# A change to a kernel

A Trainium2 kernel in Tile for eight cores. Each change is traced through the code before it is run; then its result is given, and at the end why.

## The inputs

From the reference program:

~~~python
D_MODEL = 1024
BATCH = 1
SEQ = 1024
DEPTH = 2
HEAD_DIM = 64
M_HEADS = 4
M_DIM = 64
CONV_WIDTH = 4
CHUNK = 128
S_HEADS = 8
S_KV_HEADS = 2
WINDOW = 128
D_HEADS = 4
D_QK = 32
D_V = 64
Q_BLOCK = 128
ROPE_THETA = 10000.0
D_FF = 4 * D_MODEL
EPS = 1e-6
M_WIDTH = M_HEADS * M_DIM
S_WIDTH = S_HEADS * HEAD_DIM
S_KV_WIDTH = S_KV_HEADS * HEAD_DIM
D_QK_WIDTH = D_HEADS * 2 * D_QK
D_WIDTH = D_HEADS * D_V
MIX_WIDTH = M_WIDTH + S_WIDTH + D_WIDTH
SPLIT_SIZES = (M_WIDTH, M_WIDTH, M_WIDTH, M_WIDTH, M_HEADS, M_HEADS,
               S_WIDTH, S_KV_WIDTH, S_KV_WIDTH,
               D_QK_WIDTH, D_QK_WIDTH, D_WIDTH)
IN_WIDTH = sum(SPLIT_SIZES)
kernel_name = 'hybrid_mlstm_swa_diffattn_block'
_drawn_inputs = setup_float32
def setup_float32(seed: int = 0) -> dict:
    key = jax.random.key(0)
    ks = jax.random.split(key, 21)
    f32 = jnp.float32
    def nrm(k, shape, scale):
        return jax.random.normal(k, shape, f32) * scale
    def gain(k, shape):
        return 1.0 + 0.02 * jax.random.normal(k, shape, f32)
    return {
        'x': jax.random.normal(ks[0], (BATCH, SEQ, D_MODEL), f32),
        'w_in': nrm(ks[1], (DEPTH, D_MODEL, IN_WIDTH), D_MODEL ** -0.5),
        'conv_w': nrm(ks[2], (DEPTH, CONV_WIDTH, 2 * M_WIDTH), CONV_WIDTH ** -0.5),
        'conv_b': nrm(ks[3], (DEPTH, 2 * M_WIDTH), 0.01),
        'i_bias': nrm(ks[4], (DEPTH, M_HEADS), 0.1),
        'f_bias': 3.0 + nrm(ks[5], (DEPTH, M_HEADS), 0.5),
        'm_norm_g': gain(ks[6], (DEPTH, M_WIDTH)),
        'sinks': nrm(ks[7], (DEPTH, S_HEADS), 0.5),
        'lam_q1': nrm(ks[8], (DEPTH, D_QK), 0.1),
        'lam_k1': nrm(ks[9], (DEPTH, D_QK), 0.1),
        'lam_q2': nrm(ks[10], (DEPTH, D_QK), 0.1),
        'lam_k2': nrm(ks[11], (DEPTH, D_QK), 0.1),
        'sub_g': gain(ks[12], (DEPTH, D_V)),
        'w_out': nrm(ks[13], (DEPTH, MIX_WIDTH, D_MODEL), MIX_WIDTH ** -0.5),
        'w_up': nrm(ks[14], (DEPTH, D_MODEL, D_FF), D_MODEL ** -0.5),
        'w_down': nrm(ks[15], (DEPTH, D_FF, D_MODEL), D_FF ** -0.5),
        'g_pre_mix': gain(ks[16], (DEPTH, D_MODEL)),
        'g_post_mix': gain(ks[17], (DEPTH, D_MODEL)),
        'g_pre_mlp': gain(ks[18], (DEPTH, D_MODEL)),
        'g_post_mlp': gain(ks[19], (DEPTH, D_MODEL)),
    }
def setup_float32(seed=0):
    import zlib
    import numpy as np
    out = dict(_drawn_inputs(seed))
    spreads = {}
    factors = {'conv_b': 8.0,
     'i_bias': 64.0,
     'm_norm_g': 15.801,
     'sinks': 34.022,
     'sub_g': 13.056,
     'g_post_mix': 2.798,
     'g_pre_mlp': 3.265,
     'g_post_mlp': 3.481}
    for name, (base, spread) in spreads.items():
        noise = np.random.default_rng([zlib.crc32(name.encode()), seed]).standard_normal(out[name].shape)
        drawn = base * np.exp(spread * noise) if base else spread * noise
        out[name] = __import__('jax').numpy.asarray(drawn.astype(out[name].dtype))
    for name, factor in factors.items():
        out[name] = (out[name] * factor).astype(out[name].dtype)
    return out
def setup_inputs():
    return {k: jnp.asarray(v).astype(jnp.bfloat16) for k, v in setup_float32(0).items()}
~~~

## The kernel

This version passes the check below. Parts that the changes do not touch are left out, as marked.

~~~python
import math
from contextlib import ExitStack
import numpy as np
import ml_dtypes
import concourse.bass as bass
import concourse.tile as tile
from concourse import mybir
from concourse.replica_groups import get_cc_xor_peer_info
F32 = mybir.dt.float32
BF = mybir.dt.bfloat16
ACT = mybir.ActivationFunctionType
OP = mybir.AluOpType
AX = mybir.AxisListType
# ... lines 14 to 20 left out
def _tables():
# ... lines 22 to 24 left out
    for d, sc in ((64, 64**-0.5), (64, 1.0), (32, 32**-0.5), (32, 1.0)):
# ... lines 26 to 49 left out
    ctab = np.zeros((8, 4, 24), np.float32)
# ... lines 51 to 67 left out
def kernel(tc, ins, outs):
    nc = tc.nc
    PE, V, S, G = nc.tensor, nc.vector, nc.scalar, nc.gpsimd
    tabs = {k: nc.inline_tensor(v, name=k) for k, v in _tables().items()}
    pid = nc.partition_id()
    with ExitStack() as es:
        cp = es.enter_context(tc.sbuf_pool(name="const", bufs=1))
        wp = es.enter_context(tc.sbuf_pool(name="wts", bufs=10))
        sp = es.enter_context(tc.sbuf_pool(name="work", bufs=1))
# ... lines 77 to 79 left out
        def ps(shape, dt=F32, name="s"):
            return pp.tile(shape, dt, tag="s", name=name, bufs=6)
        def acc(shape, name="acc"):
            return pp.tile(shape, F32, tag="acc", name=name, bufs=2)
# ... lines 84 to 93 left out
        S.dma_start(out=vrow[0:16, :], in_=ins["g_pre_mix"].rearrange("l (a b) -> (l a) b", b=128))
        S.dma_start(out=vrow[16:32, :], in_=ins["g_pre_mlp"].rearrange("l (a b) -> (l a) b", b=128))
        S.dma_start(out=vrow[32:64, :], in_=ins["conv_w"].rearrange("l j (a b) -> (l j a) b", b=128))
        flight = []
        gate = []
        def after(d, what):
            tc.add_manual_dep(d.ins, what.ins.name, mybir.DependencyInfo(mybir.DependencyClass.Sync, mybir.DependencyReason.DATA), reason="load order")
# ... lines 101 to 129 left out
        nc.sync.dma_start(out=xhb[:], in_=x_in[0, bass.ds((pid * 128 + 1021) % 1024, 3), :])
        ctab = load(nc.sync, "ctab", [4, 24], F32, tabs["t_ctab"][bass.ds(pid * 4, 4), :])
# ... lines 132 to 137 left out
        dqp = core2[:, 256:768].rearrange("p (m d) -> p m d", d=64)
        tri, mlt, shb = masks[:, 0:128], masks[:, 128:256], masks[0:64, 256:512]
        idfk = load(S, "idf", [128, 129], F32, tabs["t_idf"][:, :])
        idf, keep = idfk[:, 0:128], idfk[:, 128:129]
        cbr = load(G, "cbr", [1, 1024], BF, ins["conv_b"].rearrange("(o l) c -> o (l c)", o=1))
        gb = cp.tile([4, 4], BF, name="gb")
        G.dma_start(out=gb[:, 0:2], in_=ins["i_bias"].rearrange("l h -> h l"), allow_slow_non_contiguous=True)
        G.dma_start(out=gb[:, 2:4], in_=ins["f_bias"].rearrange("l h -> h l"), allow_slow_non_contiguous=True)
        blk = load(G, "blk", [4, 512], F32, tabs["t_blk"][:, :])
        def bload(q, name, n):
            return load(q, name + "_r", [128, DEPTH * n], BF, ins[name].rearrange("(o l) n -> o (l n)", o=1).to_broadcast([128, DEPTH * n]))
        sinks = bload(G, "sinks", 8)
        lamv = [bload(G, n, 32) for n in ("lam_q1", "lam_k1", "lam_q2", "lam_k2")]
        wffn = {0: [], 1: []}
        def fill():
            for l in range(DEPTH):
                for key in ("A", "B", "E", "C", "D", "O0", "O1"):
# ... lines 155 to 160 left out
        filler = fill()
        ones4 = cp.tile([4, 128], F32, name="ones4")
        V.memset(ones4[:], 1.0)
# ... lines 164 to 169 left out
        one1 = cp.tile([128, 1], F32, name="one1")
        V.memset(one1[:], 1.0)
        hT = cp.tile([128, 8, 136], BF, name="hT")
        gath = cp.tile([128, 8, PW], BF, name="gath")
        gath2 = cp.tile([64, 8, 134], F32, name="gath2")
# ... lines 175 to 178 left out
        G.tensor_copy(x[:], xb[:])
# ... lines 180 to 185 left out
        prevslot = (pid + 7) % 8
        def allgather(dst, src):
            with tc.collective(replica_groups=GROUPS, shared_outs=[dst], sems=1) as cc:
                (recv,) = cc.sems
                inc = cc.remote_dma_broadcast_einops(dst, src, remote_sem=recv, repeat="R p f -> S p R f")
                cc.wait_inc(recv, inc, acquire=[dst])
# ... lines 192 to 194 left out
        nsink = cp.tile([128, 16], F32, name="nsink")
        lam = cp.tile([128, 2], F32, name="lam")
        def raw_T(xa):
            out = []
            for hf in range(2):
                p = ps([128, 4, 128], BF, name="xT")
                for k in range(4):
                    PE.transpose(p[:, k, :], xa[:, (4 * hf + k) * 128:(4 * hf + k + 1) * 128], idb[:])
# ... lines 203 to 211 stand in the diff
            S.activation(junk[:], xa, ACT.Square, scale=1.0 / 32.0, accum_out=ss[:])
            S.activation(ss[:], ss[:], ACT.Ln, bias=epst[0:P, :])
            return ss
        def expo(src, e, name, P=128):
            r = s2.tile([P, 1], F32, name=name, padded_shape=[128, 1])
            S.activation(r[:], src[:], ACT.Exp, scale=e)
            return r
        def sig_tail(e):
            V.tensor_scalar(e, e, 1e18, None, OP.min)
            S.activation(e, e, ACT.Ln, bias=one1[:])
            S.activation(e, e, ACT.Exp, scale=-1.0)
        def rope_op(d0, d1, src, n, half, c0):
            cs = rope[:, c0:c0 + half].unsqueeze(1).to_broadcast([128, 2 * n, half])
            sn = rope[:, c0 + half:c0 + 2 * half].unsqueeze(1).to_broadcast([128, 2 * n, half])
            t1 = s2.tile([128, n, 2, half], BF, name="rt1", padded_shape=[128, 8, 2, 32])
            t2 = s2.tile([128, n, 2, half], BF, name="rt2", padded_shape=[128, 8, 2, 32])
            s3 = src.rearrange("p (n f) -> p n f", f=half)
            V.tensor_tensor(t1[:].rearrange("p n w f -> p (n w) f"), s3, cs, OP.mult)
            V.tensor_tensor(t2[:].rearrange("p n w f -> p (n w) f"), s3, sn, OP.mult)
            V.tensor_tensor(d0, t1[:, :, 0, :], t2[:, :, 1, :], OP.subtract)
            return V.tensor_tensor(d1, t1[:, :, 1, :], t2[:, :, 0, :], OP.add)
        def warm(n):
            p = ps([128, 512], name="warm")
            for _ in range(n):
# ... lines 236 to 238 left out
        b3 = blk[:].rearrange("p (h t) -> p h t", h=4)
        for l in range(DEPTH):
            W = wmix[l]
            xa = xbf
            warm(9 if l else 2)
            pt = raw_T(xa)
            if l == 0:
                pv = ps([128, 64], BF, name="pv")
# ... lines 247 to 250 left out
            gcol = vcol[:, l * 8:l * 8 + 8]
            gt_ = gain_T(pt, gcol, hT[:, :, 8:136])
# ... lines 253 to 257 left out
            def proj(w, rhs, out):
                for k in range(8):
                    PE.matmul(out, hT[:, k, 8:136], rhs(w, k), start=k == 0, stop=k == 7)
            pay = sp.tile([128, PW], BF, name="pay")
            pA = ps([128, 512])
            proj(W["A"], lambda w, k: w[:, k, :], pA[:])
            zA = sp.tile([128, 256], BF, name="zA")
            S.activation(zA[:], pA[:, 0:256], ACT.Identity, scale=r[:])
            V.memset(pay[:, PV0:PSK].rearrange("p (h d) -> p h d", d=65)[:, :, 64:65], 1.0)
            S.activation(pay[:, PV0:PSK].rearrange("p (h d) -> p h d", d=65)[:, :, 0:64], pA[:, 256:512].rearrange("p (h d) -> p h d", d=64), ACT.Identity, scale=r[:])
            rope_op(dkp[:, :, 0:16], dkp[:, :, 16:32], zA[:], 8, 16, 160)
            prb = ps([128, 128], name="prb")
# ... lines 270 to 273 left out
            if l:
                hpay = sp.tile([128, 8, 3], BF, name="hpay")
                V.tensor_tensor(hpay[:], hT[:, :, 133:136], rb[:, 128:131].unsqueeze(1).to_broadcast([128, 8, 3]), OP.mult)
                allgather(hgath[:], hpay[:].rearrange("p k t -> p (k t)"))
            pB = ps([128, 512])
            proj(W["B"], lambda w, k: w[:, k, :], pB[:])
            zB = sp.tile([128, 128], BF, name="zB")
            S.activation(zB[:], pB[:, 0:128], ACT.Identity, scale=r[:])
            skr = sp.tile([128, 2, 64], BF, name="skr")
            rope_op(skr[:, :, 0:32], skr[:, :, 32:64], zB[:], 2, 32, 64)
# ... lines 284 to 289 stand in the diff
                xsh = sp.tile([3, 1024], BF, name="xsh")
                rh = expo(lnh, -0.5, "rh", 3)
                V.tensor_scalar(xsh[:], xhb[:], rh[:], ctab[0:3, 16:17], OP.mult, OP.mult)
            ptk = ps([128, 5, 128], BF, name="ptk")
            for a in range(4):
                PE.transpose(ptk[:, a, :], dkp[:, 2 * a:2 * a + 2, :].rearrange("p m d -> p (m d)"), idb[:])
            PE.transpose(ptk[:, 4, :], skr[:].rearrange("p h d -> p (h d)"), idb[:])
            S.copy(pay[:, 0:512].rearrange("p (a b) -> p a b", a=4), ptk[:, 0:4, :])
            pk = V.tensor_copy(pay[:, PSK:PSV], ptk[:, 4, :])
            if l:
                with tc.issue_after(pk.ins):
                    pk = V.tensor_scalar(hT[:, :, 5:8], hgath[:, bass.ds(prevslot, 1), :].rearrange("p o (k t) -> p (o k) t", t=3), flag[:], None, OP.mult)
            ownk = sp.tile([128, 512], BF, name="ownk")
            S.activation(ownk[:], ptk[:, 0:4, :].rearrange("p a b -> p (a b)"), ACT.Identity, scale=keep)
            kk = sp.tile([128, 2, 128], BF, name="kk")
            V.tensor_copy(kk[:, 1, :], ptk[:, 4, :])
            allgather(gath[:], pay[:])
            seen = sp.tile([1, 1], BF, name="seen")
            gate.append(G.tensor_copy(seen[:], gath[0:1, 0, 0:1]))
            if l == 0:
                sug = bload(nc.sync, "sub_g", 64)
# ... lines 311 to 319 stand in the diff
                    PE.matmul(pg[:, g, :], W["E"][:, k, 4 * g:4 * g + 4], hT[:, k, 8:136], start=k == 0, stop=k == 7)
            if l == 0:
                with tc.issue_after(dv0.ins):
                    V.tensor_copy(gbf[:], gb[:])
            gz = sp.tile([4, 2, 128], F32, name="gz")
            with tc.issue_after(pk.ins):
                V.tensor_tensor(gz[:], pg[:], rb[0:4, 3:131].unsqueeze(1).to_broadcast([4, 2, 128]), OP.mult)
            iz = sp.tile([4, 128], F32, name="iz")
            V.tensor_scalar(iz[:], gz[:, 0, :], gbf[:, l:l + 1], None, OP.add)
            fz = sp.tile([4, 128], F32, name="fz")
            fzi = V.tensor_scalar(fz[:], gz[:, 1, :], gbf[:, 2 + l:3 + l], None, OP.add)
            fa = sp.tile([4, 128], F32, name="fa")
            S.activation(fa[:], fz[:], ACT.Abs)
            S.activation(fa[:], fa[:], ACT.Exp, scale=-1.0)
            S.activation(fa[:], fa[:], ACT.Ln, bias=one1[0:4, :])
            pE = ps([128, 512], name="pE")
            proj(W["E"], lambda w, k: w[:, k, 8:520].rearrange("p (g i d) -> p i g d", g=2, i=4), pE[:])
            zE = sp.tile([128, 512], BF, name="zE")
            S.activation(zE[:], pE[:], ACT.Identity, scale=r[:])
            if l == 0:
                pth = ps([128, 8, 4], BF, name="pth")
                for k in range(8):
                    PE.transpose(pth[:, k, 0:3], xsh[:, k * 128:(k + 1) * 128], idb[0:3, 0:3])
                V.tensor_tensor(hT[:, :, 5:8], pth[:, :, 0:3], gcol.unsqueeze(2).to_broadcast([128, 8, 3]), OP.mult)
# ... lines 344 to 346 left out
            with tc.issue_after(cui.ins) if l else ExitStack():
              (G if l else V).tensor_tensor(diag[:], idb[:].unsqueeze(1).to_broadcast([128, 16, 128]), vcolb[:, 16 * l:16 * l + 16].unsqueeze(2).to_broadcast([128, 16, 128]), OP.mult)
            for half in range(2):
                pC = ps([128, 2, 256], name="pC")
                for i in range(2):
                    for k in range(8):
                        PE.matmul(pC[:, i, 0:131], W["C"][:, k, (2 * half + i) * 128:(2 * half + i + 1) * 128], hT[:, k, 5:136], start=k == 0, stop=k == 7)
                with tc.issue_after(fzi.ins):
                  zcv = V.tensor_tensor(zc[:, 2 * half:2 * half + 2, 0:131], pC[:, :, 0:131], rb[:].unsqueeze(1).to_broadcast([128, 2, 131]), OP.mult)
            sqp = sp.tile([128, 8, 64], BF, name="sqp")
            with tc.issue_after(zcv.ins):
                rsq = rope_op(sqp[:, :, 0:32], sqp[:, :, 32:64], zE[:], 8, 32, 0)
            lf = sp.tile([4, 128], F32, name="lf")
            with tc.issue_after(rsq.ins):
                V.scalar_tensor_tensor(lf[:], fz[:], 0.0, fa[:], OP.min, OP.subtract)
            bb = sp.tile([4, 128], F32, name="bb")
            V.tensor_tensor_scan(bb[:], ones4[:], lf[:], 0.0, OP.mult, OP.add)
            aa = sp.tile([4, 128], F32, name="aa")
            V.tensor_tensor(aa[:], iz[:], bb[:], OP.subtract)
            Mp = sp.tile([4, 128], BF, name="Mp")
            V.tensor_tensor_scan(Mp[:], ones4[:], aa[:], -3e38, OP.mult, OP.max)
            nb = sp.tile([4, 128], F32, name="nb")
            S.mul(nb[:], bb[:], -1.0)
            bdM = sp.tile([4, 4, 128], BF, name="bdM", tag="n2")
            V.scalar_tensor_tensor(bdM[:], b3, -1.0, Mp[:].unsqueeze(1).to_broadcast([4, 4, 128]), OP.mult, OP.mult)
            pc = ps([128, 4, 128], name="pc")
            for a in range(4):
# ... lines 374 to 382 stand in the diff
            pts = ps([128, 4, 128], BF, name="pts")
            for i in range(4):
                PE.transpose(pts[:, i, :], sqp[:, 2 * i:2 * i + 2, :].rearrange("p g d -> p (g d)"), idb[:])
            S.copy(qz1[0:64, 0], ptd[0:64])
            S.copy(qz1[64:128, 1], ptd[64:128])
            q3 = V.tensor_copy(qzs[0:64, 0], pts[0:64])
            V.tensor_copy(qzs[64:128, 1], pts[64:128])
            ec = sp.tile([128, 4, 128], F32, name="ec", tag="m2")
            S.activation(ec[:], pc[:], ACT.Exp, scale=-1.0)
            clamp = V.tensor_scalar(ec[:], ec[:], 1e18, None, OP.min)
            S.activation(ec[:], ec[:], ACT.Ln, bias=one1[:])
            S.activation(ec[:], ec[:], ACT.Exp, scale=-1.0)
            prev = sp.tile([128, 128], BF, name="prev")
            with tc.issue_after(clamp.ins):
                V.tensor_copy(kk[:, 0, :], gath[:, bass.ds(prevslot, 1), PSK:PSV].rearrange("p o f -> p (o f)"))
                nsx = V.tensor_copy(prev[:], gath[:, bass.ds(prevslot, 1), PSV:PW].rearrange("p o f -> p (o f)"))
            if l == 0:
                with tc.issue_after(rsq.ins):
# ... lines 401 to 404 left out
            def sw_s(u):
                g = u // 2
                p = ps([128, 2, 256], name="swS")
                for w in range(2):
                    PE.matmul(p[:, w, :], qzs[:, g, 2 * (u % 2) + w, :], kk[:].rearrange("p b k -> p (b k)"), start=w == 0, stop=False)
                PE.matmul(p[:], idb[:], swam.unsqueeze(1).to_broadcast([128, 2, 256]), start=False, stop=True)
                h = slice(2 * u, 2 * u + 2)
                V.tensor_reduce(smx[:, h], p[:], AX.X, OP.max)
                V.scalar_tensor_tensor(smx[:, h], smx[:, h], -1.0, nsink[:, l * 8 + 2 * u:l * 8 + 2 * u + 2], OP.mult, OP.min)
                Pp = s2.tile([128, 2, 256], BF, name="Pp")
                for w in range(2):
                    S.activation(Pp[:, w, :], p[:, w, :], ACT.Exp, bias=smx[:, 2 * u + w:2 * u + w + 1], accum_out=sden[:, 2 * u + w:2 * u + w + 1])
                swP[u] = Pp
            def sw_t(u):
                p = ps([128, 4, 128], BF, name="swT")
                for w in range(2):
                    for b in range(2):
                        PE.transpose(p[:, 2 * w + b, :], swP[u][:, w, b * 128:(b + 1) * 128], idb[:])
                PT = sp.tile([128, 4, 128], BF, name="PTs", bufs=4)
                (S.copy if u % 2 else V.tensor_copy)(PT[:], p[:])
                swT[u] = PT
            def sw_pv(u):
                g = u // 2
                for w in range(2):
                    h = 2 * u + w
                    PE.matmul(pSo[:, h, :], swT[u][:, 2 * w, :], prev[:, g * 64:64 + g * 64], start=True, stop=False)
                    PE.matmul(pSo[:, h, :], swT[u][:, 2 * w + 1, :], pay[:, PSV + g * 64:PSV + 64 + g * 64], start=False, stop=True)
# ... lines 432 to 434 left out
            def p1(a, u):
                kc = slice(a * 128, (a + 1) * 128)
                b, hf = u // 2, u % 2
                q = qz1[:, b, a, :]
                p = ps([128, 512], name="p1")
                if hf == 0:
                    PE.matmul(p[:], q, gath[:, 0:4, kc], start=True, stop=True)
                else:
                    PE.matmul(p[:, 0:384], q, gath[:, 4:7, kc], start=True, stop=True)
                    PE.matmul(p[:, 384:512], q, ownk[:, kc], start=True, stop=False)
                    PE.matmul(p[:, 384:512], idb[:], tri, start=False, stop=True)
                red = V.tensor_reduce(dmx[:, a, b, hf:hf + 1], p[:], AX.X, OP.max, negate=True)
                if u == 3:
                    V.tensor_tensor(dqp[:, 2 * a:2 * a + 2, 32:33], dmx[:, a, :, 0:1], dmx[:, a, :, 1:2], OP.min)
                return red
            def q2(a):
                p = ps([128, 128], BF, name="q2")
                PE.transpose(p[:], dqp[:, 2 * a:2 * a + 2, :].rearrange("p m d -> p (m d)"), idb[:])
                cp_ = V.tensor_copy if a == 3 else S.copy
                cp_(qz2[0:64, 0, a, :], p[0:64, :])
                cp_(qz2[64:128, 1, a, :], p[64:128, :])
            def p2(a, u):
                kc = slice(a * 128, (a + 1) * 128)
                p = ps([128, 2, 2, 128], name="p2")
                for jj in range(2):
                    j = 2 * u + jj
                    if j < 7:
                        PE.matmul(p[:, jj], gath[:, j, kc], qz2[:, :, a, :], start=True, stop=True)
                    else:
# ... lines 464 to 471 stand in the diff
                    for j in range(8):
                        src = gath[:, j, PV0 + a * 65:PV0 + (a + 1) * 65] if j < 7 else pay[:, PV0 + a * 65:PV0 + (a + 1) * 65]
                        PE.matmul(po[:, b, :], dPT[a, j // 2][:, j % 2, b, :], src, start=j == 0, stop=j == 7)
                rd = s2.tile([128, 2], F32, name="rd")
                V.reciprocal(rd[:], po[:, :, 64])
                o1 = s2.tile([128, 64], F32, name="o1")
                V.tensor_scalar(o1[:], po[:, 1, 0:64], rd[:, 1:2], lam[:, l:l + 1], OP.mult, OP.mult)
                V.scalar_tensor_tensor(oo[:, a, :], po[:, 0, 0:64], rd[:, 0:1], o1[:], OP.mult, OP.add)
                hj = s2.tile([128, 64], BF, name="hj")
                hs = s2.tile([128, 1], F32, name="hsd")
                S.activation(hj[:], oo[:, a, :], ACT.Square, scale=0.125, accum_out=hs[:])
                S.activation(hs[:], hs[:], ACT.Ln, bias=epst[:])
                S.activation(hs[:], hs[:], ACT.Exp, scale=-0.5)
                V.scalar_tensor_tensor(mix[:, 768 + a * 64:832 + a * 64], oo[:, a, :], hs[:], sug[:, 64 * l:64 * l + 64], OP.mult, OP.mult)
            mT = sp.tile([128, 8, 128], BF, name="mT", tag="m2")
            def mix_T(ks, eng):
                p = ps([128, 4, 128], BF, name="mTp")
                for i, k in enumerate(ks):
                    PE.transpose(p[:, i, :], mix[:, k * 128:(k + 1) * 128], idb[:])
                eng(mT[:, ks[0]:ks[-1] + 1, :], p[:, 0:len(ks), :])
            def outp(ks, hf, first=False, last=False):
                for k in ks:
                    PE.matmul(py[hf][:], mT[:, k, :], W["O0" if k < 4 else "O1"][:, k % 4, hf * 512:(hf + 1) * 512], start=first and k == ks[0], stop=last and k == ks[-1])
            if l == 0:
                pW = acc([128, 512], name="pW")
                PE.matmul(pW[:], onesb[:], bdM[:].rearrange("p h t -> p (h t)"), start=True, stop=False)
                PE.matmul(pW[:], idb[:], mlt.unsqueeze(1).to_broadcast([128, 4, 128]), start=False, stop=True)
                paT = ps([128, 4], name="paT")
# ... lines 500 to 502 left out
                Wt = sp.tile([128, 4, 128], F32, name="Wt")
                for h in range(4):
                    S.activation(Wt[:, h, :], pW[:, h * 128:(h + 1) * 128], ACT.Exp, bias=aT[:, h:h + 1])
            p1(0, 0); r01 = p1(0, 1)
            mqk = sp.tile([128, 4, 128], BF, name="mqk")
            with tc.issue_after(r01.ins):
                V.tensor_tensor(mqk[:, 2:4, :], pc[:, 2:4, :], ec[:, 2:4, :], OP.mult)
            V.scalar_tensor_tensor(mqk[:, 0:2, :], pc[:, 0:2, :], 0.125, ec[:, 0:2, :], OP.mult, OP.mult)
            sw_s(0); p1(0, 2); p1(0, 3); sw_s(1)
            if l:
                pW = acc([128, 512], name="pW")
                PE.matmul(pW[:], onesb[:], bdM[:].rearrange("p h t -> p (h t)"), start=True, stop=False)
                PE.matmul(pW[:], idb[:], mlt.unsqueeze(1).to_broadcast([128, 4, 128]), start=False, stop=True)
                paT = ps([128, 4], name="paT")
# ... lines 517 to 519 left out
                Wt = sp.tile([128, 4, 128], F32, name="Wt")
                for h in range(4):
                    S.activation(Wt[:, h, :], pW[:, h * 128:(h + 1) * 128], ACT.Exp, bias=aT[:, h:h + 1])
            mix = sp.tile([128, 1024], BF, name="mix", tag="n2")
            if l:
                pD = acc([128, 256], name="pD")
                proj(W["D"], lambda w, k: w[:, k, 0:256], pD[:])
                v1 = sp.tile([128, 4, 65], BF, name="v1")
                V.memset(v1[:, :, 64:65], 1.0)
                S.activation(v1[:, :, 0:64], pD[:].rearrange("p (h d) -> p h d", h=4), ACT.Identity, scale=r[:])
            if l:
                ptr = ps([128, 2, 128], BF, name="ptr")
                for i in range(2):
                    PE.transpose(ptr[:, i, :], mqk[:, 2 + i, :], idb[:])
                kr = sp.tile([128, 2, 128], BF, name="kr")
                S.copy(kr[:], ptr[:])
            p1(1, 0); r11 = p1(1, 1); q2(0)
            if l == 0:
              with tc.issue_after(r11.ins):
                for q in range(DEPTH):
                    ex = []
                    for k2 in range(2):
# ... lines 542 to 544 left out
                        V.tensor_reduce(su[:], pr[:], AX.X, OP.add)
                        e = s2.tile([128, 1], F32, name=f"lex{k2}")
                        S.activation(e[:], su[:], ACT.Exp)
                        ex.append(e)
                    li = 0.8 - 0.6 * math.exp(-0.3 * q)
                    V.scalar_tensor_tensor(lam[:, q:q + 1], ex[1][:], -li, ex[0][:], OP.add, OP.subtract)
                    V.tensor_scalar(sug[:, 64 * q:64 * q + 64], sug[:, 64 * q:64 * q + 64], 1.0 - li, None, OP.mult)
            if l == 0:
                pD = acc([128, 256], name="pD")
                proj(W["D"], lambda w, k: w[:, k, 0:256], pD[:])
                v1 = sp.tile([128, 4, 65], BF, name="v1")
                V.memset(v1[:, :, 64:65], 1.0)
                S.activation(v1[:, :, 0:64], pD[:].rearrange("p (h d) -> p h d", h=4), ACT.Identity, scale=r[:])
            if l == 0:
                ptr = ps([128, 2, 128], BF, name="ptr")
                for i in range(2):
# ... lines 561 to 637 stand in the diff
            V.tensor_copy(wb[:], pw[:])
            cu = sp.tile([64, 32, 65], BF, name="cu", tag="f4")
# ... lines 640 to 681 stand in the diff
                    PE.matmul(pI[:, i, :], mqk[64 * par:64 * par + 64, i, :], cst[64 * par:64 * par + 64, i, :], start=True, stop=True)
                V.tensor_tensor(num[:, par::2, :], pI[:], sc3[:, 1, par::2].unsqueeze(2).to_broadcast([128, 2, 65]), OP.mult)
# ... lines 684 to 695 stand in the diff
            S.activation(hs4[:], hs4[:], ACT.Exp, scale=-0.5)
# ... lines 697 to 711 stand in the diff
                for hf in range(2):
# ... lines 713 to 724 stand in the diff
                    V.tensor_tensor(rr[:], rr[:], cc[0][:], OP.mult)
                for hf in range(2):
                    o = slice(hf * 512, (hf + 1) * 512)
                    V.scalar_tensor_tensor(xbf[:, o], pgv[:, o], rr[:], xin[:, o], OP.mult, OP.add)
                def update(behind):
                    with tc.issue_after(behind.ins):
                        V.scalar_tensor_tensor(x[:], pgv[:], rr[:], xin[:], OP.mult, OP.add)
                return update
            xup = post(py, gpm[:, l * 1024:(l + 1) * 1024], x, None)
            warm(9)
            pt = raw_T(xbf)
            h2T = sp.tile([128, 8, 128], BF, name="h2T", tag="u2")
            xup(gain_T(pt, vcol[:, 16 + l * 8:24 + l * 8], h2T[:]))
            lnm = ln_ms(xbf[:], 128)
            cc = (expo(lnm, -1.0, "c1"), expo(lnm, -2.0, "c2"))
            us = {}
            def up(i):
                wu = wffn[l][i][0]
                pu = ps([128, 4, 128], name="pu")
# ... lines 744 to 750 left out
            def down(i):
                wd = wffn[l][i][1]
                for hf in range(2):
                    for f in range(4):
                        PE.matmul(py[hf][:], us[i][:, f, :], wd[:, f, hf * 512:(hf + 1) * 512], start=i == 0 and f == 0, stop=i == 7 and f == 3)
            while len(wffn[l]) < 8:
                next(filler)
            if l + 1 < DEPTH:
                while "D" not in wmix[l + 1]:
                    next(filler)
            py = [acc([128, 512], name="py") for _ in range(2)]
# ... lines 762 to 766 left out
            xup = post(py, gpf[:, l * 1024:(l + 1) * 1024], x, cc)
        out = outs[0][0]
        with tc.collective(replica_groups=GROUPS, shared_outs=[gath[:]], sems=2) as cc:
            lanes = {}
            for arm in tc.SwitchCoreId([mybir.EngineType.Pool]):
                rank, chip = arm.logical % 8, arm.logical - arm.logical % 8
                if rank == 0:
                    cc.wait_entry_barrier(synchronizes=[gath[:]])
                for hf in range(2):
                    o = slice(hf * 512, (hf + 1) * 512)
                    if rank:
                        to = get_cc_xor_peer_info(arm.logical, rank, node_id_4=arm.node_id_4)
                        cc.remote_dma(gath[:, rank, o], xbf[:, o], remote_sem=cc.sems[hf], pid=to.peer_pid, routing_id=to.peer_routing_id, dma_engine_mask=to.peer_dma_mask)
                    else:
                        n = sum(get_cc_xor_peer_info(chip + q, q, node_id_4=arm.node_id_4).peer_dma_mask.bit_count() for q in range(1, 8))
                        cc.wait_inc(cc.sems[hf], n, acquire=[gath[:, :, o]])
        nc.sync.dma_start(out=out[0:128, :], in_=xbf[:])
        for hf in range(2):
            o = slice(hf * 512, (hf + 1) * 512)
            nc.sync.dma_start(out=out[128:1024, o].rearrange("(r p) f -> p r f", p=128), in_=gath[:, 1:8, o])
~~~

## The check

Each version is built for the chip and then run in the instruction-level simulator with its race detector on. The run must end, and the outputs must be finite and agree with the reference within bounds. A version can fail by a data race, a semaphore race, a deadlock, NaN or inf, wrong values, a read of memory that it has not written, or a refusal by the build. The simulator fills memory that was never written with NaN and refuses most reads of bytes that still belong to an earlier tile. Tile gives a tile its slot at its first write; tiles of one tag take their slots in the order in which the code first writes them, while other ready work may be reordered; a deadlock over slots is found when the kernel is built.

## Change 1, to the kernel above

~~~diff
--- before.py
+++ after.py
@@ -203,9 +203,12 @@
                 out.append(p)
             return out
         def gain_T(pt, gcol, dst):
-            for k in range(4):
-                S.activation(dst[:, k], pt[0][:, k], ACT.Identity, scale=gcol[:, k:k + 1])
-            return V.tensor_tensor(dst[:, 4:8], pt[1][:], gcol[:, 4:8].unsqueeze(2).to_broadcast([128, 4, 128]), OP.mult)
+            for hf in range(2):
+                b = 4 * hf
+                for k in range(2):
+                    S.activation(dst[:, b + k], pt[hf][:, k], ACT.Identity, scale=gcol[:, b + k:b + k + 1])
+                last = V.tensor_tensor(dst[:, b + 2:b + 4], pt[hf][:, 2:4], gcol[:, b + 2:b + 4].unsqueeze(2).to_broadcast([128, 2, 128]), OP.mult)
+            return last
         def ln_ms(xa, P):
             junk = sp.tile([P, 1024], BF, name="junk", padded_shape=[128, 1024])
             ss = s2.tile([P, 1], F32, name="ss", padded_shape=[128, 1])
@@ -284,6 +287,9 @@
             S.activation(pay[:, PSV:PW], pB[:, 128:256], ACT.Identity, scale=r[:])
             zdq = sp.tile([128, 256], BF, name="zdq")
             zq_ = S.activation(zdq[:], pB[:, 256:512], ACT.Identity, scale=r[:])
+            if l:
+                rope_op(dqp[:, :, 0:16], dqp[:, :, 16:32], zdq[:], 8, 16, 128)
+                V.memset(dqp[:, :, 32:33], 0.0)
             if l == 0:
                 with tc.issue_after(zq_.ins):
                     lnh = ln_ms(xhb[:], 3)
@@ -311,9 +317,6 @@
                 mng = bload(nc.sync, "m_norm_g", 256)
             while "O1" not in W:
                 next(filler)
-            if l == 0:
-                gpm = bload(nc.sync, "g_post_mix", 1024)
-                gpf = bload(nc.sync, "g_post_mlp", 1024)
             pg = ps([4, 2, 128], name="pg")
             for g in range(2):
                 for k in range(8):
@@ -374,9 +377,8 @@
                 for j in range(4):
                     PE.matmul(pc[:, a, :], diag[:, j * 4 + a, :], zc[:, a, j:j + 128], start=j == 0, stop=False)
                 PE.matmul(pc[:, a, :], cbr[0:1, l * 512 + a * 128:l * 512 + (a + 1) * 128], onesb[0:1, :], start=False, stop=True)
-            rope_op(dqp[:, :, 0:16], dqp[:, :, 16:32], zdq[:], 8, 16, 128)
-            if l:
-                V.memset(dqp[:, :, 32:33], 0.0)
+            if l == 0:
+                rope_op(dqp[:, :, 0:16], dqp[:, :, 16:32], zdq[:], 8, 16, 128)
             ptd = ps([128, 4, 128], BF, name="ptd")
             for a in range(4):
                 PE.transpose(ptd[:, a, :], dqp[:, 2 * a:2 * a + 2, :].rearrange("p m d -> p (m d)"), idb[:])
@@ -464,8 +466,8 @@
                         PE.matmul(p[:, jj], ownk[:, kc], qz2[:, :, a, :], start=True, stop=False)
                         PE.matmul(p[:, jj], idb[:], mlt.unsqueeze(1).to_broadcast([128, 2, 128]), start=False, stop=True)
                 PT = sp.tile([128, 2, 2, 128], BF, name="PTd", bufs=6)
-                S.activation(PT[:], p[:], ACT.Exp)
                 dPT[a, u] = PT
+                return S.activation(PT[:], p[:], ACT.Exp)
             def pvd(a):
                 po = acc([128, 2, 65], name="pDo")
                 for b in range(2):
@@ -561,77 +563,48 @@
                     PE.transpose(ptr[:, i, :], mqk[:, 2 + i, :], idb[:])
                 kr = sp.tile([128, 2, 128], BF, name="kr")
                 S.copy(kr[:], ptr[:])
-            sw_t(0); p1(1, 2); p1(1, 3); sw_t(1)
-            if l:
-                vw = sp.tile([128, 4, 65], BF, name="vw")
-                G.tensor_tensor(vw[:], v1[:], Wt[:, :, 127:128].to_broadcast([128, 4, 65]), OP.mult)
-                pU = ps([64, 4, 65], name="pU")
-                for h in range(4):
-                    PE.matmul(pU[:, h, :], kr[:, h // 2, (h % 2) * 64:(h % 2) * 64 + 64], vw[:, h, :], start=True, stop=True)
-                pay2 = sp.tile([64, 134], F32, name="pay2")
-                V.memset(pay2[:, 130:134], 0.0)
-                S.copy(pay2[:].bitcast(BF)[:, 0:260], pU[:].rearrange("p h c -> p (h c)"))
-                V.tensor_copy(pay2[0:4, 130:131], bb[:, 127:128])
-                V.tensor_copy(pay2[0:4, 131:132], Mp[:, 127:128])
-                allgather(gath2[:], pay2[:])
-            if l == 0:
-                vw = sp.tile([128, 4, 65], BF, name="vw")
-                G.tensor_tensor(vw[:], v1[:], Wt[:, :, 127:128].to_broadcast([128, 4, 65]), OP.mult)
-                pU = ps([64, 4, 65], name="pU")
-                for h in range(4):
-                    PE.matmul(pU[:, h, :], kr[:, h // 2, (h % 2) * 64:(h % 2) * 64 + 64], vw[:, h, :], start=True, stop=True)
-                pay2 = sp.tile([64, 134], F32, name="pay2")
-                V.memset(pay2[:, 130:134], 0.0)
-                S.copy(pay2[:].bitcast(BF)[:, 0:260], pU[:].rearrange("p h c -> p (h c)"))
-                V.tensor_copy(pay2[0:4, 130:131], bb[:, 127:128])
-                V.tensor_copy(pay2[0:4, 131:132], Mp[:, 127:128])
-                allgather(gath2[:], pay2[:])
+            sw_t(0); p1(1, 2); p1(1, 3); sw_t(1); p2(0, 0); sw_s(2); p2(0, 1); p1(2, 0)
+            vw = sp.tile([128, 4, 65], BF, name="vw")
+            G.tensor_tensor(vw[:], v1[:], Wt[:, :, 127:128].to_broadcast([128, 4, 65]), OP.mult)
+            pU = ps([64, 4, 65], name="pU")
+            for h in range(4):
+                PE.matmul(pU[:, h, :], kr[:, h // 2, (h % 2) * 64:(h % 2) * 64 + 64], vw[:, h, :], start=True, stop=True)
+            pay2 = sp.tile([64, 134], F32, name="pay2")
+            V.memset(pay2[:, 130:134], 0.0)
+            S.copy(pay2[:].bitcast(BF)[:, 0:260], pU[:].rearrange("p h c -> p (h c)"))
+            V.tensor_copy(pay2[0:4, 130:131], bb[:, 127:128])
+            V.tensor_copy(pay2[0:4, 131:132], Mp[:, 127:128])
+            allgather(gath2[:], pay2[:])
             gate.append(G.tensor_copy(seen[:], gath2[0:1, 0, 0:1]))
-            p2(0, 0); p2(0, 1); sw_s(2); p2(0, 2)
-            p1(2, 0); q2(1); p2(0, 3); p1(2, 1); sw_s(3); p2(1, 0); p1(2, 2); p2(1, 1); r23 = p1(2, 3)
-            pvd(0); sw_t(2); p2(1, 2); r30 = p1(3, 0); q2(2)
+            if l == 0:
+                for _ in range(2):
+                    next(filler)
+                gpm = bload(nc.sync, "g_post_mix", 1024)
+                gpf = bload(nc.sync, "g_post_mlp", 1024)
+            p2(0, 2); q2(1); p2(0, 3); p1(2, 1); sw_s(3); p2(1, 0); p1(2, 2); p2(1, 1); p1(2, 3)
             bl = gath2[0:4, :, 130]
             Ml = gath2[0:4, :, 131]
             Bx = sp.tile([4, 9], F32, name="Bx")
-            V.memset(Bx[:, 0:1], 0.0)
-            with tc.issue_after((r23 if l else r30).ins):
-              V.tensor_tensor_scan(Bx[:, 1:9], ones4[:, 0:8], bl, 0.0, OP.mult, OP.add)
+            G.memset(Bx[:, 0:1], 0.0)
+            G.tensor_tensor_scan(Bx[:, 1:9], ones4[:, 0:8], bl, 0.0, OP.mult, OP.add)
             lw = sp.tile([4, 8], F32, name="lw")
-            V.tensor_tensor(lw[:], Ml, Bx[:, 0:8], OP.subtract)
-            V.tensor_tensor(lw[:], lw[:], ctab[:, 0:8], OP.min)
+            G.tensor_tensor(lw[:], Ml, Bx[:, 0:8], OP.subtract)
+            G.tensor_tensor(lw[:], lw[:], ctab[:, 0:8], OP.min)
             mu = sp.tile([4, 4], F32, name="mu")
-            V.tensor_reduce(mu[:, 0:1], lw[:], AX.X, OP.max)
-            V.tensor_scalar(mu[:, 1:2], mu[:, 0:1], 0.0, -1.0, OP.max, OP.mult)
+            G.tensor_reduce(mu[:, 0:1], lw[:], AX.X, OP.max)
+            G.tensor_scalar(mu[:, 1:2], mu[:, 0:1], 0.0, -1.0, OP.max, OP.mult)
             ww = sp.tile([4, 8], F32, name="ww")
             S.activation(ww[:], lw[:], ACT.Exp, bias=mu[:, 1:2])
-            V.tensor_tensor(mu[:, 3:4], Bx[:, bass.ds(pid, 1)], mu[:, 1:2], OP.subtract)
+            G.tensor_tensor(mu[:, 3:4], Bx[:, bass.ds(pid, 1)], mu[:, 1:2], OP.subtract)
             bdw = sp.tile([4, 8, 4], F32, name="bdw")
-            V.tensor_tensor(bdw[:], b3[:, :, 0:8].rearrange("p h j -> p j h"), ww[:].unsqueeze(2).to_broadcast([4, 8, 4]), OP.mult)
+            G.tensor_tensor(bdw[:], b3[:, :, 0:8].rearrange("p h j -> p j h"), ww[:].unsqueeze(2).to_broadcast([4, 8, 4]), OP.mult)
             st = sp.tile([4, 3, 128], F32, name="st")
             Mt = sp.tile([4, 128], F32, name="Mt")
             G.tensor_scalar(Mt[:], Mp[:], mu[:, 3:4], None, OP.max)
             G.tensor_tensor(st[:, 0, :], Mp[:], Mt[:], OP.subtract)
             G.tensor_tensor(st[:, 2, :], nb[:], Mt[:], OP.subtract)
-            S.activation(st[:, 1, :], Mt[:], ACT.Exp, scale=-1.0, bias=mu[:, 3:4])
-            S.activation(st[:, 0:3:2, :], st[:, 0:3:2, :], ACT.Exp)
+            pvd(0); sw_t(2); p2(1, 2); p1(3, 0); q2(2)
             p2(1, 3); p1(3, 1)
-            pO = acc([128, 256], name="pO")
-            proj(W["D"], lambda w, k: w[:, k, 256:512], pO[:])
-            nr = sp.tile([128, 1], F32, name="nr")
-            V.tensor_scalar(nr[:], r[:], -1.0, None, OP.mult)
-            sgo = sp.tile([128, 256], F32, name="sgo")
-            S.activation(sgo[:], pO[:], ACT.Exp, scale=nr[:])
-            sw_t(3); p2(2, 0); p1(3, 2); p2(2, 1); r33 = p1(3, 3)
-            with tc.issue_after(r33.ins):
-                V.tensor_scalar(sgo[:], sgo[:], 1e18, None, OP.min)
-            S.activation(sgo[:], sgo[:], ACT.Ln, bias=one1[:])
-            S.activation(sgo[:], sgo[:], ACT.Exp, scale=-1.0)
-            G.tensor_tensor(sgo[:], sgo[:], mng[:, 256 * l:256 * l + 256], OP.mult)
-            pvd(1); p2(2, 2); p2(2, 3)
-            pSo = acc([128, 8, 64], name="pSo")
-            for u in range(4):
-                sw_pv(u)
-            q2(3)
             pw = ps([64, 32], name="pw")
             PE.matmul(pw[:], ones4[:, 0:64], bdw[:].rearrange("p j h -> p (j h)"), start=True, stop=True)
             wb = sp.tile([64, 32], F32, name="wb")
@@ -640,42 +613,57 @@
             cu4 = cu[:].rearrange("p (j h) c -> p j h c", h=4)
             U4 = gath2[:].rearrange("p j c -> p (j c)").bitcast(BF).rearrange("p (j c) -> p j c", j=8)[:, :, 0:260].rearrange("p j (h c) -> p j h c", h=4)
             wb4 = wb[:].rearrange("p (j h) -> p j h", h=4).unsqueeze(3)
-            V.tensor_tensor(cu4[:, 4:7], U4[:, 4:7], wb4[:, 4:7].to_broadcast([64, 3, 4, 65]), OP.mult)
-            cui = G.tensor_tensor(cu4[:, 0:4], U4[:, 0:4], wb4[:, 0:4].to_broadcast([64, 4, 4, 65]), OP.mult)
-            pvd(2)
+            cui = G.tensor_tensor(cu4[:, 0:7], U4[:, 0:7], wb4[:, 0:7].to_broadcast([64, 7, 4, 65]), OP.mult)
+            S.activation(st[:, 1, :], Mt[:], ACT.Exp, scale=-1.0, bias=mu[:, 3:4])
+            S.activation(st[:, 0:3:2, :], st[:, 0:3:2, :], ACT.Exp)
+            pO = acc([128, 256], name="pO")
+            proj(W["D"], lambda w, k: w[:, k, 256:512], pO[:])
+            nr = sp.tile([128, 1], F32, name="nr")
+            V.tensor_scalar(nr[:], r[:], -1.0, None, OP.mult)
+            sgo = sp.tile([128, 256], F32, name="sgo")
+            S.activation(sgo[:], pO[:], ACT.Exp, scale=nr[:])
+            sw_t(3); p2(2, 0); p1(3, 2); p2(2, 1); p1(3, 3)
+            pvd(1); p2(2, 2); e23 = p2(2, 3)
+            pSo = acc([128, 8, 64], name="pSo")
+            for u in range(4):
+                sw_pv(u)
+            q2(3)
+            with tc.issue_after(cui.ins):
+                G.tensor_scalar(sgo[:], sgo[:], 1e18, None, OP.min)
+            pcs = ps([128, 2, 65], name="pcs")
+            for j in range(7):
+                for w in range(2):
+                    PE.matmul(pcs[:], shb[:, 128 * w:128 * w + 128], cu[:, 4 * j + w:4 * j + 4:2, :], start=j == 0 and w == 0, stop=j == 6 and w == 1)
+            cst = sp.tile([128, 2, 65], BF, name="cst")
+            V.tensor_copy(cst[:], pcs[:])
             sc = sp.tile([128, 4, 128], BF, name="sc")
             for par in range(2):
                 pS = ps([128, 2, 128], name="pSm")
                 for i in range(2):
                     PE.matmul(pS[:, i, :], mqk[64 * par:64 * par + 64, 2 + i, :], mqk[64 * par:64 * par + 64, i, :], start=True, stop=True)
                 V.tensor_tensor(sc[:, par::2, :], pS[:], Wt[:, par::2, :], OP.mult)
-            p2(3, 0); p2(3, 1); p2(3, 2); p2(3, 3)
             pst = ps([128, 3, 4], name="pst")
             for i in range(3):
                 PE.transpose(pst[:, i, :], st[:, i, :], idf[0:4, 0:4])
             sc3 = sp.tile([128, 3, 4], F32, name="sc3")
             V.tensor_copy(sc3[:], pst[:])
-            pN = ps([128, 4, 65], name="pN")
-            for h in range(4):
-                PE.matmul(pN[:, h, :], sc[:, h, :], v1[:, h, :], start=True, stop=True)
-            numl = sp.tile([128, 4, 65], F32, name="numl")
-            S.copy(numl[:], pN[:])
-            pcs = ps([128, 2, 65], name="pcs")
-            for j in range(7):
-                for w in range(2):
-                    PE.matmul(pcs[:], shb[:, 128 * w:128 * w + 128], cu[:, 4 * j + w:4 * j + 4:2, :], start=j == 0 and w == 0, stop=j == 6 and w == 1)
-            cst = sp.tile([128, 2, 65], BF, name="cst")
-            V.tensor_copy(cst[:], pcs[:])
+            p2(3, 0); p2(3, 1); pvd(2); p2(3, 2); e33 = p2(3, 3)
+            with tc.issue_after(e33.ins):
+                S.activation(sgo[:], sgo[:], ACT.Ln, bias=one1[:])
+            S.activation(sgo[:], sgo[:], ACT.Exp, scale=-1.0)
+            G.tensor_tensor(sgo[:], sgo[:], mng[:, 256 * l:256 * l + 256], OP.mult)
             es_ = sp.tile([128, 8], F32, name="es_")
             V.tensor_tensor(es_[:], sinks[:, l * 8:l * 8 + 8], smx[:], OP.add)
             S.activation(es_[:], es_[:], ACT.Exp)
             V.tensor_tensor(sden[:], sden[:], es_[:], OP.add)
             V.reciprocal(sden[:], sden[:])
             V.tensor_tensor(mix[:, 256:768].rearrange("p (h d) -> p h d", h=8), pSo[:], sden[:].unsqueeze(2).to_broadcast([128, 8, 64]), OP.mult)
-            pvd(3)
-            mix_T((2, 3, 4, 5), S.copy)
+            pN = ps([128, 4, 65], name="pN")
+            for h in range(4):
+                PE.matmul(pN[:, h, :], sc[:, h, :], v1[:, h, :], start=True, stop=True)
+            numl = sp.tile([128, 4, 65], F32, name="numl")
+            V.tensor_tensor(numl[:], pN[:], sc3[:, 0, :].unsqueeze(2).to_broadcast([128, 4, 65]), OP.mult)
             num = sp.tile([128, 4, 65], F32, name="num")
-            G.tensor_tensor(numl[:], numl[:], sc3[:, 0, :].unsqueeze(2).to_broadcast([128, 4, 65]), OP.mult)
             for par in range(2):
                 pI = ps([128, 2, 65], name="pI")
                 for i in range(2):
@@ -684,12 +672,12 @@
             V.tensor_tensor(num[:], num[:], numl[:], OP.add)
             nq = sp.tile([128, 4, 64], F32, name="nq")
             V.tensor_tensor(nq[:], num[:, :, 0:64], num[:, :, 0:64], OP.mult)
+            hs4 = sp.tile([128, 4], F32, name="hs4")
+            V.tensor_reduce(hs4[:], nq[:], AX.X, OP.add)
             dn = sp.tile([128, 4], F32, name="dn")
             V.scalar_tensor_tensor(dn[:], num[:, :, 64], -1.0, num[:, :, 64], OP.mult, OP.max)
             V.tensor_tensor(dn[:], dn[:], sc3[:, 2, :], OP.max)
             V.reciprocal(dn[:], dn[:])
-            hs4 = sp.tile([128, 4], F32, name="hs4")
-            V.tensor_reduce(hs4[:], nq[:], AX.X, OP.add)
             V.tensor_tensor(hs4[:], hs4[:], dn[:], OP.mult)
             V.tensor_tensor(hs4[:], hs4[:], dn[:], OP.mult)
             S.activation(hs4[:], hs4[:], ACT.Ln, scale=1.0 / 64.0, bias=epst[:])
@@ -697,15 +685,17 @@
             V.tensor_tensor(hs4[:], hs4[:], dn[:], OP.mult)
             V.tensor_tensor(nq[:], num[:, :, 0:64], hs4[:].unsqueeze(2).to_broadcast([128, 4, 64]), OP.mult)
             V.tensor_tensor(mix[:, 0:256], nq[:].rearrange("p h d -> p (h d)"), sgo[:], OP.mult)
+            pvd(3)
+            mix_T((2, 3, 4, 5), S.copy)
             py = [ps([128, 512], name="py") for _ in range(2)]
             outp((2, 3, 4, 5), 0, first=True)
             outp((2, 3, 4, 5), 1, first=True)
+            mix_T((0, 1), V.tensor_copy)
+            for hf in range(2):
+                outp((0, 1), hf)
             mix_T((6, 7), S.copy)
             for hf in range(2):
-                outp((6, 7), hf)
-            mix_T((0, 1), V.tensor_copy)
-            for hf in range(2):
-                outp((0, 1), hf, last=True)
+                outp((6, 7), hf, last=True)
             def post(py, gt, xin, cc):
                 sa = s2.tile([128, 2], F32, name="psa")
                 pgv = sp.tile([128, 1024], F32, name="pgv", tag="f4", padded_shape=[128, 1040])
@@ -713,12 +703,14 @@
                     o = slice(hf * 512, (hf + 1) * 512)
                     junk = sp.tile([128, 512], BF, name="junk", padded_shape=[128, 1024])
                     S.activation(junk[:], py[hf][:], ACT.Square, scale=1.0 / 32.0, accum_out=sa[:, hf:hf + 1])
-                    V.tensor_tensor(pgv[:, o], py[hf][:], gt[:, o], OP.mult)
+                V.tensor_tensor(pgv[:, 0:512], py[0][:], gt[:, 0:512], OP.mult)
                 ss = s2.tile([128, 1], F32, name="pss")
                 if cc is None:
-                    V.tensor_tensor(ss[:], sa[:, 0:1], sa[:, 1:2], OP.add)
+                    sm = V.tensor_tensor(ss[:], sa[:, 0:1], sa[:, 1:2], OP.add)
                 else:
-                    V.scalar_tensor_tensor(ss[:], sa[:, 0:1], sa[:, 1:2], cc[1][:], OP.add, OP.mult)
+                    sm = V.scalar_tensor_tensor(ss[:], sa[:, 0:1], sa[:, 1:2], cc[1][:], OP.add, OP.mult)
+                with tc.issue_after(sm.ins):
+                    V.tensor_tensor(pgv[:, 512:1024], py[1][:], gt[:, 512:1024], OP.mult)
                 S.activation(ss[:], ss[:], ACT.Ln, bias=epst[:])
                 rr = expo(ss, -0.5, "pr")
                 if cc is not None:
~~~

### Trace

1. The diff, hunk by hunk.
 - `gain_T`: each half of `pt` is now split between S (2 blocks) and V (2 blocks).
 - Layer 1 `rope_op(dqp…)` and its memset move up behind `zdq`; layer 0 keeps the old place.
 - `gpm`/`gpf` loads move later, behind two `next(filler)` calls.
 - `p2` returns its exp instruction.
 - The attention schedule is reordered (tags `s`, `acc`, `PTd`, `PTs`, `Pp`), and the two copies of the `pay2` block become one.
 - The `Bx`…`bdw` chain, `sgo` min and all of `cu` move to G.
 - `pw`, `pcs` and `cst` move up; `numl` is one V operation reading PSUM.
 - `hs4`, `pvd(3)` and `mix_T` are reordered, and `outp` ends on (6,7).
 - `post`: `pgv` is written in two places.

2. `gain_T` indices. hf=0: b=0, S writes dst 0,1 and V writes 2:4. hf=1: b=4, S writes 4,5 from `pt[1][:, 0..1]` and V writes 6:8 from `pt[1][:, 2:4]`. All eight blocks are written once, with the matching `gcol` column. S and V now read one bank; can that collide? Tile serializes two engines on one bank of a tensor. The Trainium skill (PSUM page) makes such a pair an error only when simultaneous. The returned instruction is still on V, so `xup`'s edge on V has the right anchor.

3. `dqp` in layer 1. Writers: the rope (0:32), `V.memset(dqp[:, :, 32:33], 0.0)`, then `p1` at u==3 on column 32. The rope reads `zdq`, which the line just above writes. Could it overwrite layer 0's `dqp` before `q2(3)` of layer 0 reads it? That transpose is earlier in trace order, so the write-after-read edge holds; the data also passes through `xbf`. The memset still precedes the `ptd` transposes, and the first `p1` of layer 1 comes later. Layer 0 is unchanged.

4. `gpm`/`gpf`. First reads are in `post(py, gpm[…])` and `post(py, gpf[…])`, both after the new loads; layer 1 reuses the Python names. The two `next(filler)` calls run after `gate.append(G.tensor_copy(seen[:], gath2…))`. The generator body is left out. Its later consumers are `while` loops such as `while len(wffn[l]) < 8`, which tolerate an early advance. Weights A, B, E and C of layer 0 have all been read in code already, so early tiles taking their slots would wait on earlier instructions only.

5. `PTd` with 6 slots. The order is p2(0,0..1), (0,2), (0,3), (1,0), (1,1): six held. `pvd(0)` is next and reads the first four. Then (1,2), (1,3), (2,0), (2,1): 2+4=6 held. `pvd(1)` frees four; (2,2), (2,3), (3,0), (3,1): again 6. `pvd(2)` stands before `p2(3,2)`, frees four, and (3,2), (3,3) end at 4. A seventh tile is never needed before its release is coded.

6. `Pp` and `PTs`. `sw_s(0)`, `sw_s(1)`, `sw_t(0)`, `sw_t(1)`, then `sw_s(2)`, `sw_s(3)`, `sw_t(2)`, `sw_t(3)`: at most two `Pp` pending, as the old order also held. Four `PTs` are live until `sw_pv`, and four slots exist.

7. `acc` with 2 slots. The sequence is pW, pD, pDo0, pO, pDo1, pSo, pDo2, pDo3. pO is read by the `sgo` exp before `pvd(1)`. pSo is read by the `mix[:, 256:768]` product, after `pvd(2)`. Is a slot free for pDo2? pSo holds one and pDo1 has been read within `pvd(1)`, so yes. pDo3 comes after pSo's read. The feed-forward `py` pair follows all of these.

8. Tag `s` with 6 slots. `pw`, `pcs`, `pSm`, `pst`, `pN` and `pI` are each read shortly after being written. `py` holds two while `mTp` takes one, below six. `pc` is released by `mqk` before `sw_s(0)`. No allocation waits for a read coded after it.

9. Values between the schedule pieces. `q2(a)` needs `p1(a,3)`: p1(1,3) precedes q2(1), p1(2,3) precedes q2(2), p1(3,3) precedes q2(3). `p2(a,0)` follows `q2(a)` for a=0..3. `pvd(a)` follows `p2(a,3)` each time, `pvd(3)` included. No stale read of `dPT` or `qz2`.

10. The G chain. `G.memset(Bx[:, 0:1])`, `G.tensor_tensor_scan`, subtraction, min, `G.tensor_reduce(… AX.X, OP.max)`, `G.tensor_scalar`, `bdw`. Operands are `ones4`, `gath2`, `ctab`, `Bx`, `lw`, `mu`, `b3`, `ww`: all SBUF, so the no-PSUM rule is met. Are the scan and the free-axis reduce legal on this engine? The Trainium skill (GPSIMD page) recommends VectorE for free-axis reduction but states no prohibition; it does not say whether the scan has a Pool form. The question stays open as a build risk. Shapes agree: `Bx[:, 1:9]`, `ones4[:, 0:8]` and `bl` are [4,8].

11. Does G read what a different core wrote without a wait? The skill's GPSIMD page warns of that across Q7 cores. Partitions 0–3 belong to core 0, and Tile inserts the waits for tracked dependencies in any case. `ww` comes from S by a tracked edge. `Bx[:, bass.ds(pid, 1)]` needs `pid` on Pool; `pid` comes from `nc.partition_id()` without an engine choice, and earlier code uses it on sync and V.

12. `cu`. The old V part 4:7 and G part 0:4 become one operation, 0:7, shapes [64,7,4,65] on both inputs. `pcs` reads rows 4j+w and 4j+w+2 for j up to 6, so row 27 is the last, inside 28 written. `gath2` has three free dimensions here, as the old 0:4 form had. `cui` is defined before `tc.issue_after(cui.ins)` for `sgo` and, in layer 1, for `diag`; both are G.

13. Can PE block in a cycle? PE waits at `pw` for `bdw` (G) and at `pcs` for `cu` (G). G needs `wb` from V, and V needs `pw`. G's `sgo` min waits for `cui` and for the S exp of `pO`, whose PE work precedes `pcs`. The S Ln waits for `e33` (S) and that min. `e33` needs p2(3,3), after `pcs` on PE, which needs only `cui`, not `sgo`. All edges point backwards in code.

14. Reuse of `gath2` across layers. Layer 1's send into `gath2` follows layer 1's `pay2`, which depends on `xbf` of layer 0, hence on `num`, `cst` and `cu`. The moved G reads finish before `cu` or feed it, so remote writes cannot overtake them by that path. The unseen part of the collective is unaltered.

15. Tail. `numl` reads `pN` (PSUM) and `sc3` (SBUF), one PSUM tensor on V; `sc3` is written earlier. `hs4` is reduced before `dn`, and `nq` precedes it. `mix_T((2,3,4,5))` follows the 256:768 write, `(0,1)` follows 0:256, and `(6,7)` follows `pvd(3)`. `outp` starts at k=2 and stops at k=7, one group per bank.

16. `post`. `pgv` halves are written from `py[0]` and `py[1]`, the second behind `sm` on V. `xbf` and `update` read `pgv` after both. Tag `f4` passes from `cu` to `pgv` once `pcs` has been read out of `cu` on PE.

17. Weighing. Slots, order, coverage and deadlock paths close. The riskiest new accesses are the Pool scan and reduce on `gath2` data: their operands are legal in memory and shape, and `gath2` is written by the allgather before. What remains is only that the build might refuse these two operations on Pool. The forecast is a pass, with a refusal as the alternative.

Verdict before the run: it passes the check (chance of passing: 68 in 100).

### Result

The version was refused by the build.

~~~text
ValueError: I-726: Engine Pool is invalid for TensorScalarPtr instruction. Must be DVE. A tensor_tensor_scan runs only on the Vector engine (DVE), and the compiler refuses the program. Use nc.vector.tensor_tensor_scan
~~~

## Trying a fix

Step 10 left this open: I-726 refuses engine Pool for the TensorScalarPtr form of `G.tensor_tensor_scan(Bx[:, 1:9], …)` and demands DVE. It is the only printed scan on G; the others are on V. Only this scan has to return to V.

~~~diff
--- before.py
+++ after.py
@@ -587,5 +587,5 @@
             Bx = sp.tile([4, 9], F32, name="Bx")
             G.memset(Bx[:, 0:1], 0.0)
-            G.tensor_tensor_scan(Bx[:, 1:9], ones4[:, 0:8], bl, 0.0, OP.mult, OP.add)
+            V.tensor_tensor_scan(Bx[:, 1:9], ones4[:, 0:8], bl, 0.0, OP.mult, OP.add)
             lw = sp.tile([4, 8], F32, name="lw")
             G.tensor_tensor(lw[:], Ml, Bx[:, 0:8], OP.subtract)
~~~

The scan now runs on the engine that the message demands, and Tile orders it before the G subtraction that reads `Bx`. No tile or slot is added, and its inputs precede it in code. The main risk is a second refusal that the first one hid: `G.tensor_reduce` over `AX.X` is another operation new to Pool in the printed code. The long reordered schedule has also not run yet. Chance of passing: 55 in 100.

The patched version was refused by the build.

~~~text
AssertionError: tensor_tensor on nc.gpsimd: min with in0 dt.float32, in1 dt.float32 and out dt.float32 has no Pool-engine datapath: with a floating-point out the Pool engine runs only pow, or add, subtract and mult on floating-point inputs (neuron-cc: NCC_IBIR766 "the Pool engine only supports pow/add/subtract/mult for float TensorTensor", or NCC_IXCG966 / NCC_IXCG083 when in0 is a 32- or 64-bit integer); use nc.vector.tensor_tensor
~~~

### A second try, on top of the first

The first try cured its fault: the scan passes on V, and a second refusal that it hid now shows. Pool runs a float `tensor_tensor` only as pow, add, subtract or mult. `G.tensor_tensor(lw[:], lw[:], ctab[:, 0:8], OP.min)` has float32 `lw` and `ctab` and a float32 output, which is the case named; the change moved it from V. The other printed G `tensor_tensor` lines use mult or subtract, which are allowed. The same slip is likely in `G.tensor_reduce(mu[:, 0:1], lw[:], AX.X, OP.max)`, the next line that moved a float comparison, here over the free axis. Both need V. `G.tensor_scalar` with `OP.max` already stood in the passing kernel, for `Mt`, so the `mu` and `sgo` lines can stay, as can the rest of the chain.

~~~diff
--- before.py
+++ after.py
@@ -590,7 +590,7 @@
             lw = sp.tile([4, 8], F32, name="lw")
             G.tensor_tensor(lw[:], Ml, Bx[:, 0:8], OP.subtract)
-            G.tensor_tensor(lw[:], lw[:], ctab[:, 0:8], OP.min)
+            V.tensor_tensor(lw[:], lw[:], ctab[:, 0:8], OP.min)
             mu = sp.tile([4, 4], F32, name="mu")
-            G.tensor_reduce(mu[:, 0:1], lw[:], AX.X, OP.max)
+            V.tensor_reduce(mu[:, 0:1], lw[:], AX.X, OP.max)
             G.tensor_scalar(mu[:, 1:2], mu[:, 0:1], 0.0, -1.0, OP.max, OP.mult)
             ww = sp.tile([4, 8], F32, name="ww")
~~~

Both comparisons return to the engine that ran them before the change. The subtraction into `lw` stays on G and the `mu` scaling follows on G, so Tile adds waits from G to V and back, all pointing backwards in code. No slot is added. What may remain is a refusal of another G line, such as the two-operation `tensor_scalar`, or a slot or value fault of the reordered schedule that the build has not yet reached. Chance of passing: 66 in 100.

The patched version passed the check.

The run confirms that the build accepts the chain with the scan, the min and the reduce on V; the patched version was not run on a chip. The patch cures both refusals and gives up three operations of the move to G. "Both need V" is proven for the min alone, since no run tested the reduce by itself. The first try's "Only this scan has to return to V" is false: the min had to as well.

## Why change 1 failed

Two rules decide the case, and both come from the build's messages. A `tensor_tensor_scan` runs only on the Vector engine. With a floating-point output, Pool's `tensor_tensor` runs only pow, or add, subtract and mult on floating-point inputs, so a min has no form there. Before the change both lines stood on V, and every printed `tensor_tensor` on G was a mult or a subtract.

On a chip. The build refuses this version, so no program exists and nothing reaches a chip.

The trace in hindsight. Step 10 reached the scan and asked the right question, "Are the scan and the free-axis reduce legal on this engine?", then left it open. Step 17 ranked that gap as a residue and forecast a pass; absence of a prohibition was taken as likely permission. The printed code gave a hint: every printed scan before the change, into `bb`, `Mp` and `Bx`, stood on V.

The second fault was missed. Step 10 lists the min in the chain but asks nothing about it, and step 17 speaks of "these two operations", the scan and the reduce. An operation name found elsewhere on G was not enough: its operator and dtype mattered too. The reduce went back to V together with the min, so the passing run does not settle whether Pool would take it. `G.memset(Bx[:, 0:1], 0.0)`, also new on G in the printed code, stayed there and passed.

Step 6's "as the old order also held" is sound: the kernel that passed had the same two `Pp` tiles pending. Step 14 is incomplete: its chain orders a core's own sends after its own reads, while writes into its `gath2` also come from the peers, and the step names nothing that orders those. The patched version keeps these sends and passed, so the gap did not decide the result.

To carry over. When a change moves an operation from V to G, check that the instruction kind, with its operator and dtype, exists on Pool, apart from operand memory and shape: a `tensor_tensor_scan` does not, nor does a float `tensor_tensor` min, and the build refuses each. A refusal shows one fault at a time, so check the whole moved chain.
